# A change to a kernel

A Trainium2 kernel in Tile for eight cores. Each change is traced through the code before it is run; then its result is given, and at the end why.

## The inputs

From the reference program:

~~~python
D_MODEL = 1024
BATCH = 1
SEQ = 512
DEPTH = 1
PLE_DIM = 256
M_HEADS = 4
M_HEAD_DIM = 128
M_WIDTH = M_HEADS * M_HEAD_DIM
M_CONV = 4
M_CHUNK = 64
DA_HEADS = 4
DA_HEAD_DIM = 64
DA_V_DIM = 2 * DA_HEAD_DIM
DA_QK_WIDTH = DA_HEADS * 2 * DA_HEAD_DIM
DA_WIDTH = DA_HEADS * DA_V_DIM
Q_BLOCK = 128
REL_BUCKETS = 32
REL_MAX_DIST = 128
D_FF = 2816
FFN_CONV = 3
N_BRANCHES = 2
EPS = 1e-6
NEG_BIG = -1e30
SPLITS = (M_WIDTH, M_WIDTH, M_WIDTH, M_WIDTH, M_HEADS, M_HEADS,
          DA_QK_WIDTH, DA_QK_WIDTH, DA_WIDTH, N_BRANCHES * D_MODEL)
IN_COLS = sum(SPLITS)
kernel_name = "hybrid_mlstm_diffattn_convffn_block"
_first_inputs = setup_float32
~~~

The reference program's inputs, by name, type and shape, before any split over the cores:

~~~text
x: bfloat16 [1, 512, 1024]
p: bfloat16 [1, 1, 512, 256]
rel_bias: bfloat16 [32, 4]
norm_mix_g: bfloat16 [1, 1024]
w_in: bfloat16 [1, 1024, 5640]
b_if: bfloat16 [1, 8]
m_conv_w: bfloat16 [1, 4, 1024]
m_conv_b: bfloat16 [1, 1024]
m_norm_g: bfloat16 [1, 512]
da_lambda: bfloat16 [1, 4, 64]
da_norm_g: bfloat16 [1, 512]
w_br_m: bfloat16 [1, 512, 1024]
w_br_d: bfloat16 [1, 512, 1024]
w_out: bfloat16 [1, 1024, 1024]
norm_ffn_g: bfloat16 [1, 1024]
w_up: bfloat16 [1, 1024, 5632]
ffn_conv_w: bfloat16 [1, 3, 5632]
ffn_conv_b: bfloat16 [1, 5632]
w_down: bfloat16 [1, 2816, 1024]
norm_ple_g: bfloat16 [1, 1024]
w_ple_gate: bfloat16 [1, 1024, 1024]
w_ple: bfloat16 [1, 256, 1024]
norm_final_g: bfloat16 [1024]
~~~

## The kernel

This version passes the check below. Parts that the changes do not touch are left out, as marked.

~~~python
import math
import numpy as np
import concourse.bass as bass
from concourse import mybir
from concourse.libnrt import ArmIdentity
from concourse.kernels.custom_comms import mesh
F32 = mybir.dt.float32
BF = mybir.dt.bfloat16
H = mybir.dt.float16
A = mybir.ActivationFunctionType
O = mybir.AluOpType
X = mybir.AxisListType.X
G8 = [list(range(8))]
EPS = 1e-6
YS = 0.125
AS = 0.0625
HS = 0.0625
def input_shard_spec():
    return {"p": (None, None, ("core_a", "core_b", "hbm"), None)}
def _buckets():
    n = np.arange(512)
    me = 16
    nf = np.maximum(n, 1).astype(np.float32)
    large = me + (np.log(nf / np.float32(me)) / np.float32(math.log(128 / me)) * np.float32(16)).astype(np.int32)
    large = np.minimum(large, 31)
    return np.where(n < me, n, large)
def kernel(tc, ins, outs):
    nc = tc.nc
    V, S, P, T, SY = nc.vector, nc.scalar, nc.gpsimd, nc.tensor, nc.sync
# ... lines 30 to 51 left out
    ohd = nc.inline_tensor(oh, name="ohd")
    bscr = nc.dram_tensor("bscr", [128 * 640], BF, kind="Internal")
    from contextlib import ExitStack
    ctx = ExitStack()
    with ctx:
        sb = ctx.enter_context(tc.sbuf_pool(name="sb", bufs=1))
        sm = ctx.enter_context(tc.sbuf_pool(name="sm", bufs=1))
        def tl(shape, dt, name, tag=None):
            return sb.tile(shape, dt, name=name, tag=tag or name)
        def ld(dst, src):
            SY.dma_start(out=dst, in_=src)
        wz = tl([128, 512], BF, "wz")
        V.memset(wz[:], 0.0)
        expo = tl([128, 4], F32, "expo")
# ... lines 66 to 74 left out
        xt = tl([128, 4, 1024], BF, "xt")
# ... lines 76 to 81 left out
        ohs = tl([33, 640], H, "ohs")
        rb = tl([33, 1], BF, "rb")
        V.memset(rb[32:33, :], -1e30)
        xo = tl([128, 512], BF, "xo")
        gffn = tl([128, 512], BF, "gffn")
# ... lines 87 to 98 left out
        recv1 = tl([128, 8, 192], H, "recv1")
        idb = tl([8, 8], BF, "idb")
        gmix = tl([128, 8], BF, "gmix")
        gmixB = tl([128, 8, 128], BF, "gmixB")
        id16, sel16, idA = k16[:, 0:128], k16[:, 128:192], k16[:, 192:320]
        id32, blk32, tri32 = k32[:, 0:128], k32[:, 128:256], k32[:, 256:384]
        msk32 = k32[:, 384:512]
        idbf = kbf[:]
        w8 = tl([128, 8, 8], BF, "w8")
        b8 = tl([128, 8], BF, "b8")
        cwr = tl([8, 128], BF, "cwr")
        cbr = tl([1, 2, 128], BF, "cbr")
        gm = tl([128, 128], BF, "gm")
        bv = tl([128, 640], BF, "bv", "x1")
        BT = tl([128, 512], BF, "BT", "x1g")
        lv = tl([128, 4, 64], BF, "lv")
        gd = tl([128, 128], BF, "gd")
        rbB = tl([33, 128], BF, "rbB")
        h4 = pid & 3
        off = h4 * 128 + ((pid >> 2) & 1) * 2056
        ET = mybir.EngineType
        tiny = tl([128, 1], F32, "tiny")
        S.activation(tiny[:], expo[:, 0:1], A.Ln, scale=-2.0)
        with tc.manual_schedule(engines={ET.SP}):
            ld(xt[:, 0, :], ins["x"][0, 0:128, :])
            ld(k16[:], c16d[:, :])
            ld(ohs[:], ohd[:, :])
            ld(rb[0:32, :], ins["rel_bias"][:, bass.ds(h4, 1)])
            for i in range(1, 4):
                ld(xt[:, i, :], ins["x"][0, i * 128:(i + 1) * 128, :])
            ld(gmix[:], ins["norm_mix_g"][0].rearrange("(k p) -> p k", p=128))
        def ldmix(j):
            ld(wmix[:, :, j * 128:(j + 1) * 128], w_in[:, :, bass.ds(off + j * 512, 128)])
        def ldrest():
            for j in range(2):
                ld(wg[:, :, j * 128:(j + 1) * 128], w_in[:, :, bass.ds(pid * 128 + 3592 + j * 1024, 128)])
            for b, nm in enumerate(("w_br_m", "w_br_d")):
                for q in range(2):
                    ld(wbr[:, b * 4 + q * 2:b * 4 + q * 2 + 2, :], ins[nm][0].rearrange("(k p) c -> p k c", p=128)[:, q * 2:q * 2 + 2, :])
            for h in range(2):
                ld(xo[h * 64:(h + 1) * 64, :], ins["x"][0, bass.ds(pid * 64, 64), h * 512:(h + 1) * 512])
                ld(gffn[h * 64:(h + 1) * 64, :], ins["norm_ffn_g"][0:1, h * 512:(h + 1) * 512].broadcast_to([64, 512]))
            for b in range(4):
                ld(wo[:, b * 2:b * 2 + 2, :], ins["w_out"][0].rearrange("(k p) c -> p k c", p=128)[:, b * 2:b * 2 + 2, :])
        def dummies(pw, n):
            for _ in range(n):
                T.matmul(pw[:], wz[:, 0:128], wz[:], start=True, stop=True)
        def phase1(sp, ptile, pv, hook):
            xns, pts = [], []
            for i in range(4):
                xns.append(sp.tile([128, 1024], H, name=f"xn{i}"))
            def stat(i):
                st = sts[i]
                V.tensor_scalar(st[:, 1:2], st[:, 0:1], 1.0 / 1024, EPS, O.mult, O.add)
                P.tensor_tensor(st[:, 2:3], st[:, 1:2], expo[:, 0:1], O.pow)
            def xn(i):
                V.tensor_scalar(xns[i][:], xt[:, i, :], sts[i][:, 2:3], None, O.mult)
            def tr(i):
                pt = ptile()
                for k in range(8):
                    T.transpose(pt[:, k, :], xns[i][:, k * 128:(k + 1) * 128], id16)
                pts.append(pt)
            def ev(i):
                V.tensor_tensor(hT[:, :, i * 128:(i + 1) * 128], pts[i][:], gmixB[:], O.mult)
            stat(0)
            xn(0)
            tr(0)
            stat(1)
            xn(1)
            tr(1)
            stat(2)
            V.tensor_copy(gmixB[:], gmix[:].unsqueeze(2).broadcast_to([128, 8, 128]))
            V.tensor_copy(idb[:], id16[0:8, 0:8])
            hook(0)
            ev(0)
            vproj(pv, 0)
            stat(3)
            xn(2)
            tr(2)
            ev(1)
            vproj(pv, 1)
            xn(3)
            ev(2)
            tr(3)
            hook(1)
            vproj(pv, 2)
            ev(3)
            hook(2)
        def vproj(pv, tt):
            for k in range(8):
                T.matmul(pv[:, tt, :], hT[:, k, tt * 128:(tt + 1) * 128], wmix[:, k, 256:384], start=k == 0, stop=k == 7)
        def gmm(pgt, b, s4):
            s = b * 4 + s4
            for k in range(8):
                T.matmul(pgt[0:64, s4, :], hT[:, k, s * 64:(s + 1) * 64], wg[:, k, 0:128], start=k == 0, stop=k == 7)
                T.matmul(pgt[64:128, s4, :], hT[:, k, s * 64:(s + 1) * 64], wg[:, k, 128:256], start=k == 0, stop=k == 7)
        def gact(sp, pgt, b, E):
            tg = sp.tile([128, 4, 128], F32, name="tg", bufs=2)
            S.activation(tg[:], pgt[:], A.Tanh, scale=0.5)
            E.tensor_scalar(send1[:, b * 4:b * 4 + 4, 64:192], tg[:], 1.0, 0.5, O.add, O.mult)
        def mlstm():
            with tc.tile_pool(name="psm", bufs=1, space=bass.MemoryType.PSUM) as ps, tc.sbuf_pool(name="spm", bufs=1) as sp:
                wif = sp.tile([128, 8, 2], BF, name="wif")
                bif32 = sp.tile([128, 2], F32, name="bif32")
                cw = sp.tile([128, 8], F32, name="cw")
                dg = sp.tile([128, 8, 128], H, name="dg")
                pq_ = lambda name, shape, dt=F32: ps.tile(shape, dt, name=name, tag="pq", bufs=2)
                small = lambda name, shape, dt=F32: ps.tile(shape, dt, name=name, tag="small")
                pv = ps.tile([128, 4, 128], F32, name="pv", tag="gv")
                pre = [sp.tile([128, 515], H, name=f"pre{j}") for j in range(2)]
                v1 = sp.tile([128, 4, 129], H, name="v1")
                lfp = sp.tile([128, 4], F32, name="lfp")
                dt_ = sp.tile([128, 1], F32, name="dt_")
                for j in range(2):
                    V.memset(pre[j][:, 0:3], 0.0)
                V.memset(v1[:, :, 128:129], 1.0)
                V.memset(lfp[:, 0:1], 0.0)
                def pifm(tts):
                    for tt in tts:
                        for k in range(8):
                            T.matmul(pif[:, tt, :], hT[:, k, tt * 128:(tt + 1) * 128], wif[:, k, :], start=k == 0, stop=k == 7)
                def hook(n):
                    if n == 1:
                        pcw = small("pcw", [128, 8], BF)
                        T.transpose(pcw[:], cwr[:], idb[:])
                        S.copy(cw[:], pcw[:])
                        for j in range(8):
                            S.activation(dg[:, j, :], id16, A.Copy, scale=cw[:, j:j + 1])
                        for j in range(2):
                            V.tensor_copy(wif[:, :, j:j + 1], w8[:, :, bass.ds(h4 + 4 * j, 1)])
                            V.tensor_copy(bif32[:, j:j + 1], b8[:, bass.ds(h4 + 4 * j, 1)])
                phase1(sp, lambda: pq_("pt", [128, 8, 128], H), pv, hook)
                pif = small("pif", [128, 4, 2])
                pifm(range(4))
                z = sp.tile([128, 4], F32, name="z")
                V.tensor_scalar(z[:], pif[:, :, 1], bif32[:, 1:2], None, O.add)
                nz = sp.tile([128, 4], F32, name="nz")
                V.scalar_tensor_tensor(nz[:], z[:], -1.0, z[:], O.mult, O.min)
                az = sp.tile([128, 4], F32, name="az")
                P.tensor_tensor(az[:], ebase[:], nz[:], O.pow)
                S.activation(az[:], az[:], A.Ln, bias=1.0)
                iz = sp.tile([128, 4], F32, name="iz")
                V.tensor_scalar(iz[:], pif[:, :, 0], bif32[:, 0:1], None, O.add)
                S.activation(dt_[:], az[:, 0:1], A.Tanh)
                def proj(pq, j, ks):
                    for k in ks:
                        T.matmul(pq[:], wmix[:, k, j * 128:(j + 1) * 128], hT[:, k, :], start=k == 0, stop=k == 7)
                pq0 = pq_("pq0", [128, 512])
                proj(pq0, 0, range(8))
                S.copy(pre[0][:, 3:515], pq0[:])
                lf = sp.tile([128, 4], F32, name="lf")
                V.scalar_tensor_tensor(lf[:], z[:], 0.0, az[:], O.min, O.subtract)
                V.tensor_copy(lfp[:, 1:2], lf[:, 0:1])
                V.tensor_tensor(lfp[:, 2:3], lf[:, 0:1], lf[:, 1:2], O.add)
                V.tensor_tensor(lfp[:, 3:4], lfp[:, 2:3], lf[:, 2:3], O.add)
                vproj(pv, 3)
                S.copy(v1[:, :, 0:128], pv[:])
                pF = small("pF", [128, 4])
                T.matmul(pF[:], tri32, lf[:], start=True, stop=False)
                T.matmul(pF[:], ones32[:], lfp[:], start=False, stop=True)
                Fs = sp.tile([128, 4], F32, name="Fs")
                V.tensor_copy(Fs[:], pF[:])
                ng = sp.tile([128, 4], F32, name="ng")
                V.tensor_tensor(ng[:], Fs[:], iz[:], O.subtract)
                pq1 = pq_("pq1", [128, 512])
                proj(pq1, 1, range(3))
                pgr = small("pgr", [1, 512])
                for tt in range(4):
                    T.transpose(pgr[:, tt * 128:(tt + 1) * 128], ng[:, tt:tt + 1], id32)
                nMr = sp.tile([1, 512], F32, name="nMr")
                V.tensor_tensor_scan(nMr[:], pgr[:], zrow[:], 0.0, O.min, O.min)
                g = sp.tile([128, 4], F32, name="g")
                V.tensor_scalar(g[:], ng[:], -1.0, None, O.mult)
                proj(pq1, 1, range(3, 8))
                S.copy(pre[1][:, 3:515], pq1[:])
                def conv(j):
                    pc = pq_("pc", [128, 512])
                    T.matmul(pc[:], cbr[:, j, :], onerow[:], start=True, stop=False)
                    for t in range(4):
                        T.matmul(pc[:], dg[:, j * 4 + t, :], pre[j][:, t:t + 512], start=False, stop=t == 3)
                    return pc
                def silu(j, pc):
                    th = sp.tile([128, 512], F32, name="th", bufs=2)
                    S.activation(th[:], pc[:], A.Tanh, scale=0.5)
                    q2 = sp.tile([128, 512], H, name=f"q2{j}")
                    V.scalar_tensor_tensor(q2[:], th[:], 1.0, pc[:], O.add, O.mult)
                    return q2
                pc0 = conv(0)
                pM = ps.tile([128, 512], F32, name="pM", tag="pM")
                T.matmul(pM[:], ones32[0:1, :], nMr[:], start=True, stop=True)
                q2 = silu(0, pc0)
                pc1 = conv(1)
                pMt = small("pMt", [128, 4])
                for tt in range(4):
                    T.transpose(pMt[:, tt:tt + 1], nMr[:, tt * 128:(tt + 1) * 128], id32[0:1, 0:1])
                Ds = [sp.tile([128, 512 - 128 * st], H, name=f"D{st}") for st in range(4)]
                nMd = sp.tile([128, 4, 128], F32, name="nMd")
                V.tensor_tensor(nMd[:], pM[:].rearrange("p (a b) -> p a b", a=4), msk32.unsqueeze(1).broadcast_to([128, 4, 128]), O.add)
                def dexp(st):
                    if st < 3:
                        S.activation(Ds[st][:, 128:], pM[:, (st + 1) * 128:512], A.Exp, bias=g[:, st:st + 1])
                def dexpd(st):
                    S.activation(Ds[st][:, 0:128], nMd[:, st, :], A.Exp, bias=g[:, st:st + 1])
                dexp(0)
                dexpd(0)
                k2 = silu(1, pc1)
                pg0 = ps.tile([128, 4, 128], F32, name="pgt", tag="gv")
                gmm(pg0, 0, 0)
                gmm(pg0, 0, 1)
                dexp(1)
                dexpd(1)
                dexp(2)
                dexpd(2)
                dexpd(3)
                em = sp.tile([128, 4], F32, name="em")
                V.tensor_tensor(em[:], pMt[:], Fs[:], O.subtract)
                S.activation(em[:], em[:], A.Exp)
                Ps = []
                def score(st):
                    L = 512 - 128 * st
                    pS = pq_("pS", [128, 512])
                    T.matmul(pS[:, 0:L], k2[:, st * 128:(st + 1) * 128], q2[:, st * 128:512], start=True, stop=True)
                    Pt = sp.tile([128, L], H, name=f"P{st}")
                    V.scalar_tensor_tensor(Pt[:], pS[:, 0:L], 128 ** -0.5 / 4, Ds[st][:], O.mult, O.mult)
                    Ps.append(Pt)
                po = ps.tile([128, 4, 128], F32, name="po", tag="md")
                def oproj(tt):
                    for k in range(8):
                        T.matmul(po[:, tt, :], hT[:, k, tt * 128:(tt + 1) * 128], wmix[:, k, 384:512], start=k == 0, stop=k == 7)
                num = [ps.tile([128, 2, 256], F32, name=f"num{j}", tag=f"num{j}") for j in range(2)]
                rs = sp.tile([128, 4], F32, name="rs")
                dn = sp.tile([128, 4], F32, name="dn")
                ss = sp.tile([128, 4], F32, name="ss")
                cc = (1.0 / (0.5 * YS)) ** 2
                def nums(j):
                    for tt in (2 * j, 2 * j + 1):
                        for st in range(tt + 1):
                            T.matmul(num[j][:, tt - 2 * j, 0:129], Ps[st][:, (tt - st) * 128:(tt - st + 1) * 128], v1[:, st, :], start=st == 0, stop=st == tt)
                    for tt in (2 * j, 2 * j + 1):
                        jq = sp.tile([128, 128], F32, name="jq", bufs=2)
# ... lines 339 to 343 left out
                    V.scalar_tensor_tensor(ss[:, c], ss[:, c], cc / 128, dn[:, c], O.mult, O.add)
                    P.tensor_tensor(rs[:, c], ss[:, c], expo[:, c], O.pow)
                oproj(0)
                score(0)
# ... lines 348 to 355 left out
                tho = sp.tile([128, 4, 128], F32, name="tho")
                S.activation(tho[:], po[:], A.Tanh, scale=0.5)
                sgo = sp.tile([128, 4, 128], H, name="sgo")
                V.scalar_tensor_tensor(sgo[:], tho[:], 1.0, gm[:].unsqueeze(1).broadcast_to([128, 4, 128]), O.add, O.mult)
                gmm(pg0, 0, 2)
                gmm(pg0, 0, 3)
                gact(sp, pg0, 0, P)
                pg1 = ps.tile([128, 4, 128], F32, name="pgt1", tag="pM")
                for s4 in range(4):
                    gmm(pg1, 1, s4)
                py = small("py", [128, 512], H)
                for tt in range(4):
                    y = sp.tile([128, 128], H, name="y", bufs=4)
                    V.scalar_tensor_tensor(y[:], num[tt // 2][:, tt % 2, 0:128], rs[:, tt:tt + 1], sgo[:, tt, :], O.mult, O.mult)
                    T.transpose(py[:, tt * 128:(tt + 1) * 128], y[:], id16)
                V.tensor_copy(send1[:, :, 0:64], py[:].rearrange("p (s r) -> p s r", s=8))
                gact(sp, pg1, 1, V)
        def diffattn():
            with tc.tile_pool(name="psd", bufs=1, space=bass.MemoryType.PSUM) as ps, tc.sbuf_pool(name="spd", bufs=1) as sp:
                lam = sp.tile([128, 1], F32, name="lam")
                pv = ps.tile([128, 4, 128], F32, name="pv", tag="po", bufs=2)
                dl = sp.tile([128, 1], F32, name="dl")
                def hook(n):
                    if n == 1:
                        S.activation(dl[:], expo[:, 0:1], A.Exp)
                phase1(sp, lambda: ps.tile([128, 8, 128], H, name="pt", tag="s1", bufs=2), pv, hook)
                lp = sp.tile([128, 2, 64], F32, name="lp")
                lvv = lv[:].rearrange("p (a b) d -> p a b d", b=2)
                V.tensor_tensor(lp[:], lvv[:, :, 0, :], lvv[:, :, 1, :], O.mult)
                ls = sp.tile([128, 2], F32, name="ls")
                V.reduce_sum(ls[:], lp[:], X)
                S.activation(ls[:], ls[:], A.Exp)
                V.scalar_tensor_tensor(lam[:], ls[:, 1:2], 0.2, ls[:, 0:1], O.subtract, O.subtract)
                dv = sp.tile([128, 4, 128], H, name="dv")
                qT = sp.tile([128, 512], H, name="qT")
                kT = sp.tile([128, 512], H, name="kT")
                for j in range(2):
                    pq = ps.tile([128, 512], F32, name="pqd", tag="s1", bufs=2)
                    for k in range(8):
                        T.matmul(pq[:], wmix[:, k, j * 128:(j + 1) * 128], hT[:, k, :], start=k == 0, stop=k == 7)
                    if j == 0:
                        vproj(pv, 3)
                        S.copy(dv[:], pv[:])
                        V.tensor_scalar(qT[:], pq[:], 0.125, None, O.mult)
                    else:
                        S.copy(kT[:, 0:256], pq[:, 0:256])
                        V.tensor_copy(kT[:, 256:512], pq[:, 256:512])
                cc = (1.0 / (0.8 * YS)) ** 2
                def smm(tt):
                    L = 128 * (tt + 1)
                    p12 = []
                    for j in range(2):
                        pS = ps.tile([128, 512], F32, name=f"pS{j}", tag=f"s{j+1}", bufs=2)
                        T.matmul(pS[:, 0:L], id16, BT[:, 512 - L:512], start=True, stop=False)
                        p12.append(pS)
                    for j in range(2):
                        T.matmul(p12[j][:, 0:L], qT[j * 64:j * 64 + 64, tt * 128:(tt + 1) * 128], kT[j * 64:j * 64 + 64, 0:L], start=False, stop=True)
                    return p12
                def smax(tt, p12):
                    L = 128 * (tt + 1)
                    nm = sp.tile([128, 2], F32, name="nm", bufs=4)
                    l12 = sp.tile([128, 2], F32, name="l12", bufs=4)
                    es = []
                    for j in range(2):
                        V.tensor_reduce(nm[:, j:j + 1], p12[j][:, 0:L], X, O.max, negate=True)
                        e = sp.tile([128, 512], H, name=f"e{j}", bufs=4)
                        S.activation(e[:, 0:L], p12[j][:, 0:L], A.Exp, bias=nm[:, j:j + 1], accum_out=l12[:, j:j + 1])
                        es.append(e)
                    return es, l12
                def diag(l12):
                    r12 = sp.tile([128, 2], F32, name="r12", bufs=4)
                    V.reciprocal(r12[:], l12[:])
                    dd = sp.tile([128, 2, 128], H, name="dd", bufs=2)
                    V.tensor_scalar(dd[:, 0, :], id16, r12[:, 0:1], None, O.mult)
                    V.tensor_scalar(dd[:, 1, :], id16, r12[:, 1:2], lam[:], O.mult, O.mult)
                    return dd
                def probT(tt, es, dd):
                    pa = ps.tile([128, 512], F32, name="pa", tag="pa")
                    for st in range(tt + 1):
                        c = slice(st * 128, (st + 1) * 128)
                        for j in range(2):
                            T.matmul(pa[:, c], es[j][:, c], dd[:, j, :], start=j == 0, stop=j == 1)
                    return pa
                def evT(tt, pa):
                    L = 128 * (tt + 1)
                    aT = sp.tile([128, 512], H, name="aT", bufs=2)
                    V.tensor_copy(aT[:, 0:L], pa[:, 0:L])
                    return aT
                def av(tt, aT):
                    po = ps.tile([128, 128], F32, name="po", tag="po", bufs=2)
                    for st in range(tt + 1):
                        T.matmul(po[:], aT[:, st * 128:(st + 1) * 128], dv[:, st, :], start=st == 0, stop=st == tt)
                    return po
                def ssq(po):
                    jk = sp.tile([128, 128], F32, name="jk", bufs=2)
                    ss = sp.tile([128, 2], F32, name="ssd", bufs=4)
                    S.activation(jk[:], po[:], A.Square, accum_out=ss[:, 0:1])
                    return ss
                def srs(ss):
                    V.tensor_scalar(ss[:, 0:1], ss[:, 0:1], cc / 128, cc * EPS, O.mult, O.add)
                    P.tensor_tensor(ss[:, 1:2], ss[:, 0:1], expo[:, 0:1], O.pow)
                def fin_y(po, ss):
                    y = sp.tile([128, 128], H, name="yd", bufs=4)
                    V.scalar_tensor_tensor(y[:], po[:], ss[:, 1:2], gd[:], O.mult, O.mult)
                    return y
                p3 = smm(3)
                p2 = smm(2)
                e3, l3 = smax(3, p3)
                e2, l2 = smax(2, p2)
                pg0 = ps.tile([128, 4, 128], F32, name="pgt", tag="g")
                for s4 in range(3):
                    gmm(pg0, 0, s4)
                d3 = diag(l3)
                p1 = smm(1)
                pa3 = probT(3, e3, d3)
                gmm(pg0, 0, 3)
                e1, l1 = smax(1, p1)
                a3 = evT(3, pa3)
# ... lines 474 to 476 left out
                o3 = av(3, a3)
                gact(sp, pg0, 0, P)
                e0, l0 = smax(0, p0)
                ss3 = ssq(o3)
                a2 = evT(2, pa2)
                d1 = diag(l1)
                srs(ss3)
                pg1 = ps.tile([128, 4, 128], F32, name="pgt", tag="g")
                gmm(pg1, 1, 0)
                pa1 = probT(1, e1, d1)
                o2 = av(2, a2)
                gmm(pg1, 1, 1)
                ss2 = ssq(o2)
                a1 = evT(1, pa1)
# ... lines 491 to 494 left out
                o1 = av(1, a1)
                gmm(pg1, 1, 2)
                gmm(pg1, 1, 3)
                ss1 = ssq(o1)
                a0 = evT(0, pa0)
# ... lines 500 to 502 left out
                ss0 = ssq(o0)
                gact(sp, pg1, 1, P)
                srs(ss0)
                y1 = fin_y(o1, ss1)
                y0 = fin_y(o0, ss0)
                py = ps.tile([128, 512], H, name="pyy", tag="s1", bufs=2)
                for tt, y in ((3, y3), (2, y2), (1, y1), (0, y0)):
                    T.transpose(py[:, tt * 128:(tt + 1) * 128], y[:], id16)
                V.tensor_copy(send1[:, :, 0:64], py[:].rearrange("p (s r) -> p s r", s=8))
                dummies(ps.tile([128, 512], F32, name="pwe", tag="s2", bufs=2), 16)
        order = {ET.SP, ET.PE, ET.DVE, ET.Activation}
        sts = [sm.tile([128, 4], F32, name=f"sx{i}") for i in range(4)]
        junk = [tl([128, 1024], BF, "junk", "prod")] * 2
        with tc.tile_pool(name="ps0", bufs=1, space=bass.MemoryType.PSUM) as ps0:
            pw = ps0.tile([128, 512], F32, name="pw")
            pb = [ps0.tile([128, 512], F32, name=f"pb{j}") for j in range(2)]
            with tc.manual_schedule(engines=order):
                V.tensor_copy(rbB[:], rb[:].broadcast_to([33, 128]))
                dummies(pw, 5)
                T.matmul(pb[0][:], rbB[:], ohs[:, 0:512], start=True, stop=True)
                T.matmul(pb[1][:, 0:128], rbB[:], ohs[:, 512:640], start=True, stop=True)
                dummies(pw, 3)
                for i in range(4):
                    S.activation(junk[i % 2][:], xt[:, i, :], A.Square, accum_out=sts[i][:, 0:1])
                S.copy(bv[:, 0:512], pb[0][:])
                S.copy(bv[:, 512:640], pb[1][:, 0:128])
                ldmix(2)
                for jj in range(2):
                    ld(cwr[jj * 4:jj * 4 + 4, :], ins["m_conv_w"][0][:, bass.ds(h4 * 128 + 512 * jj, 128)])
                ld(w8[:], w_in[:, :, 2048:2056])
                ld(b8[:], ins["b_if"][0:1, :].broadcast_to([128, 8]))
                ldmix(0)
                for jj in range(2):
                    ld(cbr[:, jj, :], ins["m_conv_b"][0:1, bass.ds(h4 * 128 + 512 * jj, 128)])
                ld(bscr[:].rearrange("(p f) -> p f", p=128), bv[:])
                ldmix(1)
                ld(BT[:], bass.AP(bscr, 127, [[639, 128], [1, 512]]))
                ld(lv[:], ins["da_lambda"][0:1].broadcast_to([128, 4, 64]))
                ld(k32[:], c32d[:, :])
                ld(kbf[:], cbd[:, :])
                ldmix(3)
                ld(gd[:], ins["da_norm_g"][0:1, bass.ds(h4 * 128, 128)].broadcast_to([128, 128]))
                ld(gm[:], ins["m_norm_g"][0:1, bass.ds(h4 * 128, 128)].broadcast_to([128, 128]))
                ldrest()
        side = [ArmIdentity(k, n=128).logical % 8 >= 4 for k in range(128)]
        alike, span = [], {0}
        for x in range(1, 128):
            if x not in span and all(side[k] == side[k ^ x] for k in range(128)):
                alike.append(x)
                span |= {y ^ x for y in span}
        order1 = {ET.PE, ET.DVE, ET.Activation}
        for arm in tc.SwitchCoreId([ET.SP, ET.PE, ET.DVE, ET.Activation, ET.Pool], n=128, alike=alike):
            with tc.manual_schedule(engines=order1):
                if side[arm]:
                    diffattn()
                else:
                    mlstm()
        mesh.tile_mesh_alltoall_device(tc, recv1[:], send1[:], replica_groups=G8)
        ps2 = ctx.enter_context(tc.tile_pool(name="ps2", bufs=1, space=bass.MemoryType.PSUM))
        pw2 = ps2.tile([128, 512], F32, name="pw2")
        def warm(n, rhs):
            for _ in range(n):
                T.matmul(pw2[:], wz[:, 0:128], rhs, start=True, stop=True)
        V.tensor_copy(wu[0:1, 0:1, 0:1], recv1[0:1, 0:1, 0:1])
        V.tensor_copy(wpl[0:1, 0:1, 0:1], recv1[0:1, 0:1, 0:1])
        w_up = ins["w_up"][0].rearrange("(k p) c -> p k c", p=128)
        wdn = ins["w_down"][0]
        with tc.manual_schedule(engines={mybir.EngineType.SP}):
            for kq in range(2):
                for j in (1, 0):
                    ld(wu[:, kq * 4:kq * 4 + 4, j * 352:(j + 1) * 352], w_up[:, kq * 4:kq * 4 + 4, bass.ds(pid * 352 + 2816 * j, 352)])
            for j in range(2):
                ld(fcr[0:3, j * 352:(j + 1) * 352], ins["ffn_conv_w"][0][:, bass.ds(pid * 352 + 2816 * j, 352)])
                ld(fcr[3:4, j * 352:(j + 1) * 352], ins["ffn_conv_b"][0:1, bass.ds(pid * 352 + 2816 * j, 352)])
            ld(pr[:], ins["p"][0, 0])
            for h in range(2):
                ld(gple[h * 64:(h + 1) * 64, :], ins["norm_ple_g"][0:1, h * 512:(h + 1) * 512].broadcast_to([64, 512]))
                ld(gfin[h * 64:(h + 1) * 64, :], ins["norm_final_g"][h * 512:(h + 1) * 512].unsqueeze(0).broadcast_to([64, 512]))
            ld(wpl[:], ins["w_ple"][0].rearrange("(k p) c -> p k c", p=128))
            ld(wd[:, 0:2, :], wdn[bass.ds(pid * 352, 256), :].rearrange("(k p) c -> p k c", p=128))
            ld(wd[0:96, 2, :], wdn[bass.ds(pid * 352 + 256, 96), :])
        big = lambda name, w=512: ps2.tile([128, w], F32, name=name, tag="big", bufs=5)
        dgl = tl([128, 1], F32, "dgl")
        S.activation(dgl[:], recv1[:, 0, 0:1], A.Gelu_apprx_tanh)
        order3 = {ET.PE, ET.DVE, ET.Activation}
        prod = tl([128, 1024], H, "prod")
        mxT = tl([128, 8, 64], H, "mxT")
        pmx = [ps2.tile([128, 4, 64], F32, name=f"pmx{i}", tag=("tr", "small")[i]) for i in range(2)]
        x1 = tl([128, 512], F32, "x1")
        x1g = tl([128, 512], F32, "x1g")
        st1 = sm.tile([128, 4], F32, name="st1")
# ... lines 594 to 596 left out
        jk = sm.tile([128, 256], F32, name="jkr", bufs=2)
        hv = lambda t: [t[:, 0:256], t[:, 256:512]]
        def rstd(st, halves, shadow):
            pst = ps2.tile([128, 1], F32, name="pst", tag="small")
            for c in range(2):
                S.activation(jk[:], halves[c], A.Square, accum_out=st[:, c:c + 1])
                T.matmul(pst[:], blk32, st[:, c:c + 1], start=c == 0, stop=c == 1)
            shadow()
            V.tensor_scalar(st[:, 2:3], pst[:], 1.0 / 1024, EPS, O.mult, O.add)
            P.tensor_tensor(st[:, 3:4], st[:, 2:3], expo[:, 0:1], O.pow)
            return st[:, 3:4]
        with tc.manual_schedule(engines=order3):
            warm(6, wz[:])
            pab = [big("pab") for _ in range(2)]
            for hh in range(2):
                for k in range(4):
                    T.matmul(pab[hh][0:64, :], recv1[:, k, 0:64], wbr[:, k, hh * 512:(hh + 1) * 512], start=k == 0, stop=k == 3)
                    T.matmul(pab[hh][64:128, :], recv1[:, 4 + k, 0:64], wbr[:, 4 + k, hh * 512:(hh + 1) * 512], start=k == 0, stop=k == 3)
            for hh in range(2):
                for q in range(2):
                    V.tensor_tensor(prod[:, hh * 512 + q * 256:hh * 512 + q * 256 + 256].rearrange("p (a b) -> p a b", a=2),
                                    pab[hh][:, q * 256:q * 256 + 256].rearrange("p (a b) -> p a b", a=2),
                                    recv1[:, hh * 4 + q * 2:hh * 4 + q * 2 + 2, 64:192], O.mult)
                    for k in (hh * 4 + q * 2, hh * 4 + q * 2 + 1):
                        T.matmul(pmx[hh][:, k - 4 * hh, :], prod[:, k * 128:(k + 1) * 128], sel16, start=True, stop=True)
                S.copy(mxT[:, hh * 4:hh * 4 + 4, :], pmx[hh][:])
            pz = [big("pz", 256) for _ in range(2)]
            for kq in range(2):
# ... lines 625 to 629 left out
            for c in range(2):
                V.scalar_tensor_tensor(hv(x1)[c], pz[c][:], 1.0 / YS, hv(xo)[c], O.mult, O.add)
            r1 = rstd(st1, hv(x1), lambda: V.tensor_tensor(x1g[:], x1[:], gffn[:], O.mult))
            warm(3, prod[:, 0:512])
            ph2 = [ps2.tile([128, 256], H, name=f"ph2{c}", tag=("tr", "small")[c]) for c in range(2)]
            V.tensor_scalar(hv(h2)[0], hv(x1g)[0], r1, None, O.mult)
            S.activation(hv(h2)[1], hv(x1g)[1], A.Copy, scale=r1)
            for c in range(2):
                for j in range(2):
                    T.transpose(ph2[c][:, j * 128:(j + 1) * 128], h2[:, c * 256 + j * 128:c * 256 + (j + 1) * 128], id16)
            V.tensor_copy(send2[0][:], ph2[0][:])
            V.tensor_copy(send2[1][:], ph2[1][:])
        with tc.collective(replica_groups=G8, shared_outs=[recv2[0][:], recv2[1][:]], sems=2) as cc_:
            for c in range(2):
                cc_.remote_dma_broadcast_einops(recv2[c][:], send2[c][:], remote_sem=cc_.sems[c], repeat="R p f -> S p R f")
# ... lines 645 to 652 left out
        ir1 = sm.tile([128, 1], F32, name="ir1")
        x1h = tl([128, 512], H, "x1h", "prod")
        x1l = tl([128, 512], H, "x1l", "mxT")
        with tc.manual_schedule(engines=order3):
            pfc = ps2.tile([128, 6, 4], BF, name="pfc", tag="small")
            for i, (c0, cn) in enumerate(mt):
                T.transpose(pfc[0:cn, i, :], fcr[:, c0:c0 + cn], idb[0:4, 0:4])
            ppT = ps2.tile([128, 2, 64], BF, name="ppT", tag="tr")
# ... lines 661 to 687 left out
        def up(part, i, mid=None):
            cn = mt[i][1]
            c0 = part * 352 + mt[i][0]
            pu = big("pu")
            for kk in range(8):
                j, h = kk // 2, kk % 2
                T.matmul(pu[0:cn, :], wu[:, h * 4 + j, c0:c0 + cn], recv2[j // 2][:, :, (j % 2) * 128 + h * 64:(j % 2) * 128 + h * 64 + 64], start=kk == 0, stop=kk == 7)
            return pu
        def convdve(pu, mi, cn):
            yg = sm.tile([128, 512], F32, name="yg", bufs=3)
            S.activation(yg[0:cn, :], pu[0:cn, :], A.Identity, scale=fcw[0:cn, mi, 2:3], bias=fcw[0:cn, mi, 3:4])
            V.scalar_tensor_tensor(yg[0:cn, 1:512], pu[0:cn, 0:511], fcw[0:cn, mi, 1:2], yg[0:cn, 1:512], O.mult, O.add)
            V.scalar_tensor_tensor(yg[0:cn, 2:512], pu[0:cn, 0:510], fcw[0:cn, mi, 0:1], yg[0:cn, 2:512], O.mult, O.add)
            return yg
        send3 = [tl([128, 8, 256], H, f"send3{c}", "wmix" if c == 0 else "wg") for c in range(2)]
        recv3 = [tl([128, 8, 256], H, f"recv3{c}", "xt" if c == 0 else None) for c in range(2)]
        def down(pd, s, c, i):
            cn = mt[i][1]
            for h in range(2):
                o = h * 512 + c * 256
                T.matmul(pd[h * 64:(h + 1) * 64, :], act[0:cn, i, s * 64:(s + 1) * 64], wd[0:cn, i, o:o + 256], start=i == 0, stop=i == 2)
        def dstore(pd, s, c):
            if s % 2:
                V.tensor_copy(send3[c][:, s, :], pd[:])
            else:
                S.copy(send3[c][:, s, :], pd[:])
        vp = [sm.tile([128, 514], H, name=f"vp{j}") for j in range(2)]
        for j in range(2):
            V.memset(vp[j][:, 0:2], 0.0)
        with tc.manual_schedule(engines={ET.PE}):
            for i in range(2):
# ... lines 719 to 721 left out
                gel = sm.tile([128, 512], H, name="gel", bufs=2)
# ... lines 723 to 728 left out
            gel = sm.tile([128, 512], H, name="gel", bufs=2)
# ... lines 730 to 742 left out
            for q in range(2):
                pvc = ps2.tile([128, 256], F32, name=f"pvc{q}", tag=("tr", "small")[q])
# ... lines 745 to 769 left out
        st2 = sm.tile([128, 4], F32, name="st2")
        sc2 = sm.tile([128, 1], F32, name="sc2")
# ... lines 772 to 774 left out
        st3 = sm.tile([128, 4], F32, name="st3")
        fin = tl([128, 512], BF, "fin")
        with tc.manual_schedule(engines=order3):
# ... lines 778 to 781 left out
            phg = [ps2.tile([128, 256], H, name=f"phg{c}", tag=("tr", "pw2")[c]) for c in range(2)]
            pst = ps2.tile([128, 1], F32, name="pst2", tag="small")
            pz2 = [big("pz2", 256) for _ in range(2)]
            def plemm(c, j0):
                for jj in (j0, j0 + 1):
                    for kh in range(2):
                        for h in range(2):
                            o = h * 512 + c * 256
                            T.matmul(pz2[c][h * 64:(h + 1) * 64, :], hgT[:, jj * 128 + kh * 64:jj * 128 + kh * 64 + 64], wpg[:, kh * 4 + jj, o:o + 256], start=jj == 0 and kh == 0, stop=jj == 3 and kh == 1)
            def sum2(c):
                for r in range(8):
                    T.matmul(px2[c][:], idA, recv3[c][:, r, :], start=False, stop=r == 7)
                V.tensor_tensor(hv(hg)[c], px2[c][:], hv(gr)[c], O.mult)
                S.activation(jk[:], px2[c][:], A.Square, accum_out=st2[:, c:c + 1])
            def hgt(c):
                for j in range(2):
                    T.transpose(phg[c][:, j * 128:(j + 1) * 128], hg[:, (2 * c + j) * 128:(2 * c + j + 1) * 128], id16)
                V.tensor_copy(hv(hgT)[c], phg[c][:])
                V.tensor_tensor(hv(base)[c], px2[c][:], hv(pwh)[c], O.add)
            def psum2(c):
                T.matmul(pst[:], blk32, st2[:, c:c + 1], start=c == 0, stop=c == 1)
# ... lines 803 to 828 left out
~~~

## The check

Each version is built for the chip and then run in the instruction-level simulator with its race detector on. The run must end, and the outputs must be finite and agree with the reference within bounds. A version can fail by a data race, a semaphore race, a deadlock, NaN or inf, wrong values, a read of memory that it has not written, or a refusal by the build. The simulator fills memory that was never written with NaN and refuses most reads of bytes that still belong to an earlier tile. Tile gives a tile its slot at its first write; tiles of one tag take their slots in the order in which the code first writes them, while other ready work may be reordered; a deadlock over slots is found when the kernel is built. The race detector takes semaphore waits and drains, with what follows from them, as order. Queue order serves between TensorE's matmuls and transposes, except in the row-tile case below; on another engine it does not order a compute instruction's write after an earlier compute instruction's read, whatever the distance. It also counts as data races, when nothing orders them, two engines on one PSUM bank and 32-partition quadrant, reads included; two matmuls from different row tiles of one tiling mode into one bank and quadrant; and two Pool instructions in which different Q7 cores both read or both write the same 16 partitions, the cores being counted from each operand's start partition. A wait on an engine's compute instruction covers its earlier compute instructions. Most reads of SBUF or PSUM bytes last written under another tensor's name are refused, padding included.

## Change 1, to the kernel above

~~~diff
--- before.py
+++ after.py
@@ -114,6 +114,8 @@
         lv = tl([128, 4, 64], BF, "lv")
         gd = tl([128, 128], BF, "gd")
         rbB = tl([33, 128], BF, "rbB")
+        wif = tl([128, 8, 2], BF, "wif")
+        bif32 = tl([128, 2], F32, "bif32")
         h4 = pid & 3
         off = h4 * 128 + ((pid >> 2) & 1) * 2056
         ET = mybir.EngineType
@@ -122,11 +124,11 @@
         with tc.manual_schedule(engines={ET.SP}):
             ld(xt[:, 0, :], ins["x"][0, 0:128, :])
             ld(k16[:], c16d[:, :])
-            ld(ohs[:], ohd[:, :])
-            ld(rb[0:32, :], ins["rel_bias"][:, bass.ds(h4, 1)])
             for i in range(1, 4):
                 ld(xt[:, i, :], ins["x"][0, i * 128:(i + 1) * 128, :])
             ld(gmix[:], ins["norm_mix_g"][0].rearrange("(k p) -> p k", p=128))
+            ld(ohs[:], ohd[:, :])
+            ld(rb[0:32, :], ins["rel_bias"][:, bass.ds(h4, 1)])
         def ldmix(j):
             ld(wmix[:, :, j * 128:(j + 1) * 128], w_in[:, :, bass.ds(off + j * 512, 128)])
         def ldrest():
@@ -143,10 +145,16 @@
         def dummies(pw, n):
             for _ in range(n):
                 T.matmul(pw[:], wz[:, 0:128], wz[:], start=True, stop=True)
-        def phase1(sp, ptile, pv, hook):
-            xns, pts = [], []
+        def phase1(sp, ps0, pv):
+            pw = ps0.tile([128, 512], F32, name="pw")
+            pb = [ps0.tile([128, 512], F32, name=f"pb{j}") for j in range(2)]
+            sts, xns, pts = [], [], []
             for i in range(4):
+                sts.append(sp.tile([128, 4], F32, name=f"st{i}"))
                 xns.append(sp.tile([128, 1024], H, name=f"xn{i}"))
+            def sq(i):
+                junk = sp.tile([128, 1024], BF, name="junk")
+                S.activation(junk[:], xt[:, i, :], A.Square, accum_out=sts[i][:, 0:1])
             def stat(i):
                 st = sts[i]
                 V.tensor_scalar(st[:, 1:2], st[:, 0:1], 1.0 / 1024, EPS, O.mult, O.add)
@@ -154,12 +162,15 @@
             def xn(i):
                 V.tensor_scalar(xns[i][:], xt[:, i, :], sts[i][:, 2:3], None, O.mult)
             def tr(i):
-                pt = ptile()
+                pt = ps0.tile([128, 8, 128], H, name="pt", bufs=2)
                 for k in range(8):
                     T.transpose(pt[:, k, :], xns[i][:, k * 128:(k + 1) * 128], id16)
                 pts.append(pt)
             def ev(i):
                 V.tensor_tensor(hT[:, :, i * 128:(i + 1) * 128], pts[i][:], gmixB[:], O.mult)
+            for i in range(4):
+                sq(i)
+            dummies(pw, 9)
             stat(0)
             xn(0)
             tr(0)
@@ -169,7 +180,11 @@
             stat(2)
             V.tensor_copy(gmixB[:], gmix[:].unsqueeze(2).broadcast_to([128, 8, 128]))
             V.tensor_copy(idb[:], id16[0:8, 0:8])
-            hook(0)
+            V.tensor_copy(rbB[:], rb[:].broadcast_to([33, 128]))
+            T.matmul(pb[0][:], rbB[:], ohs[:, 0:512], start=True, stop=True)
+            T.matmul(pb[1][:, 0:128], rbB[:], ohs[:, 512:640], start=True, stop=True)
+            S.copy(bv[:, 0:512], pb[0][:])
+            S.copy(bv[:, 512:640], pb[1][:, 0:128])
             ev(0)
             vproj(pv, 0)
             stat(3)
@@ -180,10 +195,11 @@
             xn(3)
             ev(2)
             tr(3)
-            hook(1)
             vproj(pv, 2)
+            for j in range(2):
+                V.tensor_copy(wif[:, :, j:j + 1], w8[:, :, bass.ds(h4 + 4 * j, 1)])
+                V.tensor_copy(bif32[:, j:j + 1], b8[:, bass.ds(h4 + 4 * j, 1)])
             ev(3)
-            hook(2)
         def vproj(pv, tt):
             for k in range(8):
                 T.matmul(pv[:, tt, :], hT[:, k, tt * 128:(tt + 1) * 128], wmix[:, k, 256:384], start=k == 0, stop=k == 7)
@@ -198,13 +214,11 @@
             E.tensor_scalar(send1[:, b * 4:b * 4 + 4, 64:192], tg[:], 1.0, 0.5, O.add, O.mult)
         def mlstm():
             with tc.tile_pool(name="psm", bufs=1, space=bass.MemoryType.PSUM) as ps, tc.sbuf_pool(name="spm", bufs=1) as sp:
-                wif = sp.tile([128, 8, 2], BF, name="wif")
-                bif32 = sp.tile([128, 2], F32, name="bif32")
                 cw = sp.tile([128, 8], F32, name="cw")
                 dg = sp.tile([128, 8, 128], H, name="dg")
                 pq_ = lambda name, shape, dt=F32: ps.tile(shape, dt, name=name, tag="pq", bufs=2)
                 small = lambda name, shape, dt=F32: ps.tile(shape, dt, name=name, tag="small")
-                pv = ps.tile([128, 4, 128], F32, name="pv", tag="gv")
+                pv = gv
                 pre = [sp.tile([128, 515], H, name=f"pre{j}") for j in range(2)]
                 v1 = sp.tile([128, 4, 129], H, name="v1")
                 lfp = sp.tile([128, 4], F32, name="lfp")
@@ -217,17 +231,11 @@
                     for tt in tts:
                         for k in range(8):
                             T.matmul(pif[:, tt, :], hT[:, k, tt * 128:(tt + 1) * 128], wif[:, k, :], start=k == 0, stop=k == 7)
-                def hook(n):
-                    if n == 1:
-                        pcw = small("pcw", [128, 8], BF)
-                        T.transpose(pcw[:], cwr[:], idb[:])
-                        S.copy(cw[:], pcw[:])
-                        for j in range(8):
-                            S.activation(dg[:, j, :], id16, A.Copy, scale=cw[:, j:j + 1])
-                        for j in range(2):
-                            V.tensor_copy(wif[:, :, j:j + 1], w8[:, :, bass.ds(h4 + 4 * j, 1)])
-                            V.tensor_copy(bif32[:, j:j + 1], b8[:, bass.ds(h4 + 4 * j, 1)])
-                phase1(sp, lambda: pq_("pt", [128, 8, 128], H), pv, hook)
+                pcw = small("pcw", [128, 8], BF)
+                T.transpose(pcw[:], cwr[:], idb[:])
+                S.copy(cw[:], pcw[:])
+                for j in range(8):
+                    S.activation(dg[:, j, :], id16, A.Copy, scale=cw[:, j:j + 1])
                 pif = small("pif", [128, 4, 2])
                 pifm(range(4))
                 z = sp.tile([128, 4], F32, name="z")
@@ -302,7 +310,7 @@
                 dexp(0)
                 dexpd(0)
                 k2 = silu(1, pc1)
-                pg0 = ps.tile([128, 4, 128], F32, name="pgt", tag="gv")
+                pg0 = gv
                 gmm(pg0, 0, 0)
                 gmm(pg0, 0, 1)
                 dexp(1)
@@ -370,15 +378,13 @@
                     T.transpose(py[:, tt * 128:(tt + 1) * 128], y[:], id16)
                 V.tensor_copy(send1[:, :, 0:64], py[:].rearrange("p (s r) -> p s r", s=8))
                 gact(sp, pg1, 1, V)
+                dummies(ps.tile([128, 512], F32, name="pwe", tag="md"), 8)
         def diffattn():
             with tc.tile_pool(name="psd", bufs=1, space=bass.MemoryType.PSUM) as ps, tc.sbuf_pool(name="spd", bufs=1) as sp:
                 lam = sp.tile([128, 1], F32, name="lam")
-                pv = ps.tile([128, 4, 128], F32, name="pv", tag="po", bufs=2)
+                pv = gv
                 dl = sp.tile([128, 1], F32, name="dl")
-                def hook(n):
-                    if n == 1:
-                        S.activation(dl[:], expo[:, 0:1], A.Exp)
-                phase1(sp, lambda: ps.tile([128, 8, 128], H, name="pt", tag="s1", bufs=2), pv, hook)
+                S.activation(dl[:], expo[:, 0:1], A.Exp)
                 lp = sp.tile([128, 2, 64], F32, name="lp")
                 lvv = lv[:].rearrange("p (a b) d -> p a b d", b=2)
                 V.tensor_tensor(lp[:], lvv[:, :, 0, :], lvv[:, :, 1, :], O.mult)
@@ -462,7 +468,7 @@
                 p2 = smm(2)
                 e3, l3 = smax(3, p3)
                 e2, l2 = smax(2, p2)
-                pg0 = ps.tile([128, 4, 128], F32, name="pgt", tag="g")
+                pg0 = gv
                 for s4 in range(3):
                     gmm(pg0, 0, s4)
                 d3 = diag(l3)
@@ -481,7 +487,7 @@
                 a2 = evT(2, pa2)
                 d1 = diag(l1)
                 srs(ss3)
-                pg1 = ps.tile([128, 4, 128], F32, name="pgt", tag="g")
+                pg1 = gv
                 gmm(pg1, 1, 0)
                 pa1 = probT(1, e1, d1)
                 o2 = av(2, a2)
@@ -509,23 +515,14 @@
                 for tt, y in ((3, y3), (2, y2), (1, y1), (0, y0)):
                     T.transpose(py[:, tt * 128:(tt + 1) * 128], y[:], id16)
                 V.tensor_copy(send1[:, :, 0:64], py[:].rearrange("p (s r) -> p s r", s=8))
-                dummies(ps.tile([128, 512], F32, name="pwe", tag="s2", bufs=2), 16)
+                dummies(ps.tile([128, 512], F32, name="pwe", tag="s2", bufs=2), 18)
         order = {ET.SP, ET.PE, ET.DVE, ET.Activation}
-        sts = [sm.tile([128, 4], F32, name=f"sx{i}") for i in range(4)]
-        junk = [tl([128, 1024], BF, "junk", "prod")] * 2
-        with tc.tile_pool(name="ps0", bufs=1, space=bass.MemoryType.PSUM) as ps0:
-            pw = ps0.tile([128, 512], F32, name="pw")
-            pb = [ps0.tile([128, 512], F32, name=f"pb{j}") for j in range(2)]
+        psg = tc.tile_pool(name="psg", bufs=1, space=bass.MemoryType.PSUM)
+        gctx = ExitStack()
+        gv = gctx.enter_context(psg).tile([128, 4, 128], F32, name="gv")
+        with tc.tile_pool(name="ps0", bufs=1, space=bass.MemoryType.PSUM) as ps0, tc.sbuf_pool(name="sp0", bufs=1) as sp0:
             with tc.manual_schedule(engines=order):
-                V.tensor_copy(rbB[:], rb[:].broadcast_to([33, 128]))
-                dummies(pw, 5)
-                T.matmul(pb[0][:], rbB[:], ohs[:, 0:512], start=True, stop=True)
-                T.matmul(pb[1][:, 0:128], rbB[:], ohs[:, 512:640], start=True, stop=True)
-                dummies(pw, 3)
-                for i in range(4):
-                    S.activation(junk[i % 2][:], xt[:, i, :], A.Square, accum_out=sts[i][:, 0:1])
-                S.copy(bv[:, 0:512], pb[0][:])
-                S.copy(bv[:, 512:640], pb[1][:, 0:128])
+                phase1(sp0, ps0, gv)
                 ldmix(2)
                 for jj in range(2):
                     ld(cwr[jj * 4:jj * 4 + 4, :], ins["m_conv_w"][0][:, bass.ds(h4 * 128 + 512 * jj, 128)])
@@ -557,6 +554,7 @@
                     diffattn()
                 else:
                     mlstm()
+        gctx.close()
         mesh.tile_mesh_alltoall_device(tc, recv1[:], send1[:], replica_groups=G8)
         ps2 = ctx.enter_context(tc.tile_pool(name="ps2", bufs=1, space=bass.MemoryType.PSUM))
         pw2 = ps2.tile([128, 512], F32, name="pw2")
@@ -606,7 +604,6 @@
             P.tensor_tensor(st[:, 3:4], st[:, 2:3], expo[:, 0:1], O.pow)
             return st[:, 3:4]
         with tc.manual_schedule(engines=order3):
-            warm(6, wz[:])
             pab = [big("pab") for _ in range(2)]
             for hh in range(2):
                 for k in range(4):
~~~

### Trace

1. Hunks in order.
 - `wif`, `bif32` move from `mlstm` to the lasting pool `sb`.
 - SP prologue: the `ohs` and `rb` loads move behind `xt` and `gmix`.
 - `phase1` takes `(sp, ps0, pv)`, allocates `pw`, `pb`, `sts`, `xns`, `junk`, `pt` itself, and gains `sq` and nine dummies.
 - The hook calls in `phase1` give way to inline code: `rbB`, two bias matmuls, two copies to `bv`, and the `wif`/`bif32` copies from `w8`/`b8`.
 - `mlstm`: hook and `phase1` call removed, `pcw` inline, `pv` and `pg0` become `gv`; eight dummies on tag "md".
 - `diffattn`: `pv`, `pg0`, `pg1` become `gv`; dummies go from 16 to 18.
 - Main part: pools `psg`, `ps0`, `sp0`; `phase1(sp0, ps0, gv)` replaces the warmup and stands before `ldmix(2)`.
 - `gctx.close()` follows the arms; `warm(6, wz[:])` is removed.

2. PSUM banks. In the common part: `gv` 1, `pw` 1, `pb` 2, and `pt` with 8*128*2 = 2048 bytes, 1 bank, times two bufs: 6 of 8. In `mlstm`: pq 2, small 1, pM 1, md 1, num0 and num1 2, which is 7, plus `gv` 1 = 8. In `diffattn`: po 2, s1 2, s2 2, pa 1, which is 7, plus `gv` 1 = 8. The former "gv" and "g" banks are gone, so both arms fit exactly. In SBUF, `sp0` holds four `xn` of 2 KiB, one `junk` of 2 KiB and small tiles, about 10 KiB, closed before the arms open their pools; `xns` leave those pools. Not near a provable limit from what can be summed.

3. Prologue order. Does the late `ohs`/`rb` load starve a reader? The readers are `V.tensor_copy(rbB[:], rb[:].broadcast_to([33, 128]))` and the two `pb` matmuls. Both are traced after `ld(ohs[:], ohd[:, :])` and `ld(rb[0:32, :], ...)`, and `V.memset(rb[32:33, :], -1e30)` comes earlier too. Tile makes them wait on those DMAs. Closed.

4. First trips of the new `phase1`. `sq(0)` to `sq(3)` write `junk` in one slot and `sts[i][:, 0:1]`; each later one is an overwrite that Tile tracks. `dummies(pw, 9)` reads `wz`, memset earlier. `stat(0)` reads column 0 and writes columns 1 and 2; `expo` is read by Pool in SBUF, which is legal. `xn(0)` reads `xt[:, 0, :]`, loaded. `tr(0)` reads `xns[0]` and `id16`, loaded as `k16`. `tr(1)` takes the second `pt` slot; `tr(2)` comes after `ev(0)`, which frees the first, and `tr(3)` after `ev(1)`. No slot cycle.

5. The bias matmuls: `pb[0]` gets 512 fp32 columns, one bank, and `pb[1]` 128 columns. ACT copies them to `bv` in SBUF. `ld(bscr..., bv[:])` is traced later, so the DMA waits on the copies. Closed.

6. `ev(0)` writes `hT[:, :, 0:128]` from `pts[0]` and `gmixB`; `gmixB` was written just above from the loaded `gmix`. Then comes `vproj(pv, 0)`: `T.matmul(pv[:, tt, :], hT[:, k, ...], wmix[:, k, 256:384], ...)`, for k = 0 to 7. Who writes `wmix[:, :, 256:384]` before this read? The writer is `ldmix(2)`, since j = 2 gives columns 256 to 384. In the new code the block reads `phase1(sp0, ps0, gv)` and only then `ldmix(2)`. `ldmix` is a definition above, and none of its calls, (2), (0), (1), (3), stands before `phase1`.

7. Could the manual schedule put the SP load ahead all the same? SP's own queue does not contain `phase1` work, so it could issue the load early if nothing held it. But Tile derives dependencies from access history at the moment each instruction is traced. When the matmul is traced, the history of `wmix` holds no write to those columns, so no read-after-write edge and no wait on the DMA is made. When `ldmix(2)` is traced, it sees earlier readers and gets a write-after-read edge: the load must wait for `vproj(pv, 0)`, `(pv, 1)` and `(pv, 2)`. The order is thus fixed the wrong way round: three of the four `vproj` calls read columns not yet loaded. Only `vproj(pv, 3)`, in the arms, follows the load.

8. The passing version called `phase1` inside the arms, after every `ldmix`; the removed calls in `mlstm` and `diffattn` carried exactly that order. The part left out where `wmix` is declared could hold an earlier write, but no printed line shows one, and the weight data itself comes only through `ldmix`. Even a hypothetical fill would give wrong values rather than a right result.

9. Same question for `wif`: `V.tensor_copy(wif[:, :, j:j + 1], w8[:, :, bass.ds(h4 + 4 * j, 1)])` for j = 0 and 1, and `bif32` from `b8`. `ld(w8[:], ...)` and `ld(b8[:], ...)` stand after `ldmix(2)` and so after `phase1`. Both reads precede their only printed writers. A second instance of the same fault, later in the queue.

10. How does it show itself? Tile gives a slot at the first write, and here the first access of `wmix` is a read. The builder may refuse a read of a tile with no writer, or form a cycle: the reader needs a slot that the later load would give, and the load waits for the reader. If it gives the address anyway, the simulator meets NaN-filled bytes as never-written memory. The rules given do not settle which; the plain defect is a read before any write.

11. Remaining places. `cwr` is read in `mlstm` through `T.transpose(pcw[:], cwr[:], idb[:])`, after its loads; `idb` was written in `phase1`. `pg0 = gv` in `mlstm` starts after `S.copy(v1[:, :, 0:128], pv[:])`; the tile history orders it. In `diffattn`, `pg1 = gv` begins with `gmm(pg1, 1, 0)`, traced after `gact(sp, pg0, 0, P)` has read `pg0` on ACT, so PE waits. `gmm` writes partitions 0 to 63 and 64 to 127, different quadrants; the Trainium skill's page on PSUM clears bits per bank and quadrant, and each group there ends before the next starts.

12. `pwe` on tag "md" follows `po`, last read by `tho`. Removing `warm(6, wz[:])` leaves `warm(3, ...)` as first writer of `pw2`; nothing reads `pw2` as data. `prod` no longer shares its slot with `junk`. No fault there.

13. Weighing. The read of `wmix` columns 256 to 384 by `vproj(pv, 0)` before `ldmix(2)` holds on every schedule, because the load is held behind the reader. The `w8`/`b8` reads follow. The forecast is a read of memory never written, with a build-time deadlock or refusal as the lesser chance.

Verdict before the run: it reads memory that it has not written, or goes out of bounds (chance of passing: 3 in 100).

### Result

The version read memory that it had not written, or went out of bounds.

~~~text
concourse.bass_interp.WorkerFailure: Worker process crashed during simulation: 1 (exit code 1), 2 (exit code 1), 3 (exit code 1), 4 (exit code 1), 5 (exit code 1), 6 (exit code 1), 7 (exit code 1), 8 (exit code 1)
Worker 1 raised RuntimeError: Attempt to read data for sbuf tensor wmix_123 (id: 16) accessed memory that's uninitialized
(The other workers' errors are in this exception's `raised`, and on stderr.)
~~~

## Trying a fix

Steps 6 and 7 found this fault: the sbuf tensor `wmix_123` in worker 1's message is `wmix`, read by `vproj(pv, 0)` before `ldmix(2)`. Step 9 names the same slip for `w8` and `b8`. `phase1` must follow those three loads yet precede the `bscr` store, which reads `bv`.

~~~diff
--- before.py
+++ after.py
@@ -523,5 +523,4 @@
         with tc.tile_pool(name="ps0", bufs=1, space=bass.MemoryType.PSUM) as ps0, tc.sbuf_pool(name="sp0", bufs=1) as sp0:
             with tc.manual_schedule(engines=order):
-                phase1(sp0, ps0, gv)
                 ldmix(2)
                 for jj in range(2):
@@ -532,4 +531,5 @@
                 for jj in range(2):
                     ld(cbr[:, jj, :], ins["m_conv_b"][0:1, bass.ds(h4 * 128 + 512 * jj, 128)])
+                phase1(sp0, ps0, gv)
                 ld(bscr[:].rearrange("(p f) -> p f", p=128), bv[:])
                 ldmix(1)
~~~

Traced after `ldmix(2)`, `w8` and `b8`, the readers in `phase1` wait for those loads, and `bv` is still written before the `bscr` store. No moved load needs a result of `phase1`, so the move closes no cycle. Each arm uses 7 PSUM banks beside `gv`, 8 in all. What remains is a second fault hidden by the early crash, in the shared `gv` or in a left-out line; none shows in the printed code. Chance of passing: 85 in 100.

The patched version passed the check.

The run confirms that the order in the patch is enough, `w8` and `b8` included; no run tested those two reads alone, and the patched version was not run on a chip. It cures the fault and gives up only the call's place ahead of the loads. Directly after the `b8` load would serve too. The forecast's "No moved load" is wrong: the patch moves the call `phase1(sp0, ps0, gv)`, and no load.

## Why change 1 failed

Tile builds its waits from the accesses already traced. A load traced after a read does not feed that read; it becomes a write that must follow it. The message agrees with this, and so does the pass after a patch that changes nothing but the order.

In the original kernel `phase1` was called inside the arms, after every `ldmix`, and that order protected the same lines.

A chip would be harmed too (not run): by the code, the V projection of three of four row blocks would use stale SBUF bytes as weights.

The trace in hindsight. The cause was reached. Steps 6 and 7 decided it, and they hold: they name the reader, its only printed writer and the reversed edge. Step 10 left open whether the build would refuse or deadlock; the result settles that the program was built and the simulator stopped on the read. Step 8 leaned on the left-out declaration of `wmix`, and step 12's "first writer of `pw2`" on left-out lines before `warm(3, prod[:, 0:512])`. The second fault, step 9's `w8` and `b8` reads, is not named by any message; the patched version lacks it, because both loads now precede `phase1`.

To carry over. When a block of compute is moved earlier in a Tile kernel, list each tile it reads and find the write, by a load or by an engine, that is traced before it; a write traced afterwards is held behind the read instead of feeding it.
